# Routing prologue pulled into the end of the mid phase, with the input projections and the SiLU of the first tile reordered

A Trainium2 kernel in raw Bass, reviewed for correctness before it was run.

## The reference

~~~python
import math
import jax, jax.numpy as jnp
from jax import lax
import numpy as np
D_MODEL = 1024
BATCH = 1
SEQ = 512
DEPTH = 2
MIX_WIDTH = D_MODEL
DIFF_HEADS = 4
DIFF_D = D_MODEL // 16
DIFF_DV = 2 * DIFF_D
GLA_HEADS = 4
GLA_DV = D_MODEL // 8
GLA_DK = GLA_DV // 2
GLA_GATE_RANK = 16
GLA_GATE_NORMALIZER = 16.0
GLA_CHUNK = 64
PEER_HEADS = 8
PEER_N_KEYS = 128
PEER_N_EXPERTS = PEER_N_KEYS * PEER_N_KEYS
PEER_D_KEY = 256
PEER_TOPK = 16
PEER_TOKEN_BLOCK = 128
ATTN_Q_BLOCK = 128
RMS_EPS = 1e-6
IN_SIZES = (
    DIFF_HEADS * 2 * DIFF_D,
    DIFF_HEADS * 2 * DIFF_D,
    DIFF_HEADS * DIFF_DV,
    GLA_HEADS * GLA_DK,
    GLA_HEADS * GLA_DK,
    GLA_HEADS * GLA_DV,
    GLA_HEADS * GLA_DV,
    GLA_GATE_RANK,
)
IN_COLS = sum(IN_SIZES)
kernel_name = "hymba_diffattn_gla_peer"
def _split_points():
    pts, acc = [], 0
    for s in IN_SIZES[:-1]:
        acc += s
        pts.append(acc)
    return pts
def rms_norm(x, w):
    xf = x.astype(jnp.float32)
    y = xf * lax.rsqrt(jnp.mean(xf * xf, axis=-1, keepdims=True) + RMS_EPS)
    return (y * w.astype(jnp.float32)).astype(x.dtype)
def diff_attention(q, k, v, q_norm_w, k_norm_w, lam, lam_init, out_norm_w):
    B, T = q.shape[0], q.shape[1]
    q = rms_norm(q, q_norm_w) * (DIFF_D ** -0.5)
    k = rms_norm(k, k_norm_w)
    nb = T // ATTN_Q_BLOCK
    qb = q.reshape(B, nb, ATTN_Q_BLOCK, DIFF_HEADS, 2, DIFF_D).transpose(1, 0, 2, 3, 4, 5)
    kpos = jnp.arange(T)
    def block(args):
        qi, i = args
        s = jnp.einsum('bqhmd,bkhmd->bhmqk', qi, k, preferred_element_type=jnp.float32)
        qpos = i * ATTN_Q_BLOCK + jnp.arange(ATTN_Q_BLOCK)
        mask = kpos[None, :] <= qpos[:, None]
        p = jax.nn.softmax(jnp.where(mask, s, -jnp.inf), axis=-1)
        a = p[:, :, 0] - lam * p[:, :, 1]
        return jnp.einsum('bhqk,bkhe->bqhe', a.astype(v.dtype), v)
    o = lax.map(block, (qb, jnp.arange(nb)))
    o = o.transpose(1, 0, 2, 3, 4).reshape(B, T, DIFF_HEADS, DIFF_DV)
    o = rms_norm(o, out_norm_w) * (1.0 - lam_init)
    return o.reshape(B, T, DIFF_HEADS * DIFF_DV)
def gla_chunked(q, k, v, g_log, out_gate, out_norm_w):
    B, T = q.shape[0], q.shape[1]
    C = GLA_CHUNK
    n = T // C
    out_dtype = v.dtype
    def chunks(a):
        return a.astype(jnp.float32).reshape(B, n, C, GLA_HEADS, a.shape[-1]).transpose(0, 3, 1, 2, 4)
    qc = chunks(q) * (GLA_DK ** -0.5)
    kc, vc, gc = chunks(k), chunks(v), chunks(g_log)
    b = jnp.cumsum(gc, axis=3)
    b_last = b[:, :, :, -1:, :]
    q_dec = qc * jnp.exp(b)
    k_inv = kc * jnp.exp(-b)
    k_dec = kc * jnp.exp(b_last - b)
    causal = jnp.tril(jnp.ones((C, C), dtype=bool))
    A = jnp.where(causal, jnp.einsum('bhnid,bhnjd->bhnij', q_dec, k_inv), 0.0)
    o_intra = jnp.einsum('bhnij,bhnje->bhnie', A, vc)
    U = jnp.einsum('bhncd,bhnce->nbhde', k_dec, vc)
    decay = jnp.exp(b_last[:, :, :, 0, :]).transpose(2, 0, 1, 3)
    def step(S, inp):
        dec, u = inp
        return dec[..., None] * S + u, S
    S0 = jnp.zeros((B, GLA_HEADS, GLA_DK, GLA_DV), jnp.float32)
    _, S_prev = lax.scan(step, S0, (decay, U))
    o_inter = jnp.einsum('bhncd,nbhde->bhnce', q_dec, S_prev)
    o = (o_intra + o_inter).transpose(0, 2, 3, 1, 4).reshape(B, T, GLA_HEADS, GLA_DV)
    o = rms_norm(o, out_norm_w) * jax.nn.silu(out_gate.astype(jnp.float32))
    return o.reshape(B, T, GLA_HEADS * GLA_DV).astype(out_dtype)
def peer(h, w_q, sub_keys, u_tab, v_tab):
    B, T, D = h.shape
    nt = (B * T) // PEER_TOKEN_BLOCK
    hb = h.reshape(nt, PEER_TOKEN_BLOCK, D)
    tb, kk = PEER_TOKEN_BLOCK, PEER_TOPK
    def block(xb):
        q = (xb @ w_q).reshape(tb, PEER_HEADS, 2, PEER_D_KEY // 2)
        s = jnp.einsum('thcd,hckd->thck', q, sub_keys, preferred_element_type=jnp.float32)
        top_s, top_i = lax.top_k(s, kk)
        cand = top_s[:, :, 0, :, None] + top_s[:, :, 1, None, :]
        cand_idx = top_i[:, :, 0, :, None] * PEER_N_KEYS + top_i[:, :, 1, None, :]
        best_s, best_pos = lax.top_k(cand.reshape(tb, PEER_HEADS, kk * kk), kk)
        expert = jnp.take_along_axis(cand_idx.reshape(tb, PEER_HEADS, kk * kk), best_pos, axis=-1)
        gate = jax.nn.softmax(best_s, axis=-1)
        u = u_tab[expert]
        act = jax.nn.gelu(jnp.einsum('td,thkd->thk', xb, u, preferred_element_type=jnp.float32),
                          approximate=False)
        w = (gate * act).astype(xb.dtype)
        return jnp.einsum('thk,thkd->td', w, v_tab[expert])
    return lax.map(block, hb).reshape(B, T, D)
def setup_inputs(seed: int = 0) -> dict:
    key = jax.random.key(seed)
    ks = jax.random.split(key, 20)
    def nrm(k, shape, scale):
        return jax.random.normal(k, shape, jnp.float32) * scale
    return {
        "x": nrm(ks[0], (BATCH, SEQ, D_MODEL), 1.0),
        "attn_norm_w": 1.0 + nrm(ks[1], (DEPTH, D_MODEL), 0.02),
        "w_in": nrm(ks[2], (DEPTH, D_MODEL, IN_COLS), D_MODEL ** -0.5),
        "diff_q_norm_w": 1.0 + nrm(ks[3], (DEPTH, DIFF_D), 0.02),
        "diff_k_norm_w": 1.0 + nrm(ks[4], (DEPTH, DIFF_D), 0.02),
        "lambda_q1": nrm(ks[5], (DEPTH, DIFF_D), 0.1),
        "lambda_k1": nrm(ks[6], (DEPTH, DIFF_D), 0.1),
        "lambda_q2": nrm(ks[7], (DEPTH, DIFF_D), 0.1),
        "lambda_k2": nrm(ks[8], (DEPTH, DIFF_D), 0.1),
        "diff_out_norm_w": 1.0 + nrm(ks[9], (DEPTH, DIFF_DV), 0.02),
        "gla_gate_w2": nrm(ks[10], (DEPTH, GLA_GATE_RANK, GLA_HEADS * GLA_DK), GLA_GATE_RANK ** -0.5),
        "gla_gate_b": nrm(ks[11], (DEPTH, GLA_HEADS * GLA_DK), 0.01),
        "gla_out_norm_w": 1.0 + nrm(ks[12], (DEPTH, GLA_DV), 0.02),
        "w_out": nrm(ks[13], (DEPTH, MIX_WIDTH, D_MODEL), MIX_WIDTH ** -0.5),
        "ffn_norm_w": 1.0 + nrm(ks[14], (DEPTH, D_MODEL), 0.02),
        "peer_w_q": nrm(ks[15], (DEPTH, D_MODEL, PEER_HEADS * PEER_D_KEY), D_MODEL ** -0.5),
        "peer_sub_keys": nrm(ks[16], (DEPTH, PEER_HEADS, 2, PEER_N_KEYS, PEER_D_KEY // 2),
                             (PEER_D_KEY // 2) ** -0.5),
        "peer_u": nrm(ks[17], (DEPTH, PEER_N_EXPERTS, D_MODEL), D_MODEL ** -0.5),
        "peer_v": nrm(ks[18], (DEPTH, PEER_N_EXPERTS, D_MODEL), PEER_HEADS ** -0.5),
    }
def reference(x, attn_norm_w, w_in, diff_q_norm_w, diff_k_norm_w, lambda_q1, lambda_k1,
              lambda_q2, lambda_k2, diff_out_norm_w, gla_gate_w2, gla_gate_b, gla_out_norm_w,
              w_out, ffn_norm_w, peer_w_q, peer_sub_keys, peer_u, peer_v):
    B, T, _ = x.shape
    split_pts = _split_points()
    for l in range(DEPTH):
        h = rms_norm(x, attn_norm_w[l])
        proj = h @ w_in[l]
        d_q, d_k, d_v, g_q, g_k, g_v, g_out, g_lr = jnp.split(proj, split_pts, axis=-1)
        lam_init = 0.8 - 0.6 * math.exp(-0.3 * l)
        lam = (jnp.exp(jnp.sum(lambda_q1[l].astype(jnp.float32) * lambda_k1[l].astype(jnp.float32)))
               - jnp.exp(jnp.sum(lambda_q2[l].astype(jnp.float32) * lambda_k2[l].astype(jnp.float32)))
               + lam_init)
        diff_o = diff_attention(
            d_q.reshape(B, T, DIFF_HEADS, 2, DIFF_D),
            d_k.reshape(B, T, DIFF_HEADS, 2, DIFF_D),
            d_v.reshape(B, T, DIFF_HEADS, DIFF_DV),
            diff_q_norm_w[l], diff_k_norm_w[l], lam, lam_init, diff_out_norm_w[l])
        g_log = jax.nn.log_sigmoid((g_lr @ gla_gate_w2[l] + gla_gate_b[l]).astype(jnp.float32)) \
            / GLA_GATE_NORMALIZER
        gla_o = gla_chunked(
            g_q.reshape(B, T, GLA_HEADS, GLA_DK),
            g_k.reshape(B, T, GLA_HEADS, GLA_DK),
            g_v.reshape(B, T, GLA_HEADS, GLA_DV),
            g_log.reshape(B, T, GLA_HEADS, GLA_DK),
            g_out.reshape(B, T, GLA_HEADS, GLA_DV),
            gla_out_norm_w[l])
        mix = jnp.concatenate([diff_o.astype(x.dtype), gla_o.astype(x.dtype)], axis=-1)
        x = x + mix @ w_out[l]
        h = rms_norm(x, ffn_norm_w[l])
        x = x + peer(h, peer_w_q[l], peer_sub_keys[l], peer_u[l], peer_v[l])
    return x
_drawn_inputs = setup_inputs
def setup_inputs(seed=0):
    import zlib
    import numpy as np
    out = dict(_drawn_inputs(seed))
    spreads = {}
    factors = {'gla_gate_b': 4.12}
    for name, (base, spread) in spreads.items():
        noise = np.random.default_rng([zlib.crc32(name.encode()), seed]).standard_normal(out[name].shape)
        drawn = base * np.exp(spread * noise) if base else spread * noise
        out[name] = __import__('jax').numpy.asarray(drawn.astype(out[name].dtype))
    for name, factor in factors.items():
        out[name] = (out[name] * factor).astype(out[name].dtype)
    return out
~~~

## The kernel before

This version passed the check below.

Parts that the change does not touch are left out, as marked.

~~~python
import math
from contextlib import ExitStack
import concourse.bass as bass
from concourse import mybir
F32 = mybir.dt.float32
U32 = mybir.dt.uint32
BF16 = mybir.dt.bfloat16
ALU = mybir.AluOpType
ACT = mybir.ActivationFunctionType
AX_X = mybir.AxisListType.X
P = 128
EPS = 1e-6
GLA_CHUNK = 64
GATE_NORMALIZER = 16.0
TOPK = 16
HALF = 2
W_COLS = 512
U_RING = 6
V_RING = 6
W_RING = 2
DIAGS = 4
ACT_BANKS = 3
DVE_BANKS = 3
V_EVERY = 4
LEAD = 14
LOWEST = -3.0e38
MASKED = -1.0e30
# ... lines 28 to 33 left out
def trunk(nc, x, attn_norm_w, w_in, q_norm_w, k_norm_w, lq1, lk1, lq2, lk2, diff_norm_w, gate_w2, gate_b,
          gla_norm_w, w_out, ffn_norm_w, w_q, keys_t, peer_u, peer_v, out):
    _, SEQ, D = x.shape
    LAYERS = w_in.shape[0]
    RANK, GK = gate_w2.shape[1:]
    HD = diff_norm_w.shape[1]
    DD = q_norm_w.shape[1]
    QH = D // 2
    HEADS = QH // HD
    GD = GK // HEADS
    PAIRS = HEADS // 2
    KC = D // P
    TILES = SEQ // P
    HALVES = TILES // HALF
    FRONTS = LAYERS * HALVES
    GROUPS = keys_t.shape[2]
    KEYS = keys_t.shape[3]
    PH = GROUPS // 2
    EXPERTS = peer_u.shape[1]
    PROJ_ORDER = (0, 1, 3, 2, 4, 5)
    PROJ = len(PROJ_ORDER)
    GPC = W_COLS // P
    CHUNKS = LAYERS * TILES * PH
    SLOTS = TOPK
    HPC = GPC // 2
    V_DVE = SLOTS // V_EVERY
    V_PE = SLOTS - V_DVE
    HTOK = HALF * P
    SMALL_LOADS = 16 * LAYERS * 11
    u_rows = peer_u.rearrange("l e d -> (l e) d")
    v_rows = peer_v.rearrange("l e d -> (l e) d")
    LAM_INIT = [0.8 - 0.6 * math.exp(-0.3 * l) for l in range(LAYERS)]
    NORM_PARTS = 5
    QK_AT = 2 * 2 * HALF - 1
    QK_FLIP_AT = QK_AT + 8
    LR_AT = QK_AT + 4
    ATTN_AT = QK_FLIP_AT + HALF + 1
    ATTN_STEP = 5
    ATTN_STEPS = HALF * HEADS // 2
    GLA_AT = (LR_AT + 2, LR_AT + 16)
    FINISH_AT = (ATTN_AT + 14, ATTN_AT + 24)
    MIX_AT = (ATTN_AT + 23, FINISH_AT[1] + 5)
    OUT_AT = tuple(p + 2 for p in MIX_AT)
    OUT_STEPS = 2 * D // W_COLS
    STATS_AT = tuple(p + OUT_STEPS for p in OUT_AT)
    MID_STEPS = STATS_AT[1] + 4
    PROJ_STEPS = 2 * PROJ * HALF
    ROUTE_TILE = 5
    ROUTE_STEP = HALF * ROUTE_TILE
    ROUTE_LAG = 7
    QJ = GROUPS // GPC
    QS = GPC // 2 + HALF
    ROUTE_PARTS = QJ * ROUTE_STEP + ROUTE_LAG
    def product_at(p):
        if p < PROJ_STEPS:
            return ("in", *divmod(p // 2, HALF)) if p % 2 == 0 else None
        for i in range(HALF):
            if p in range(OUT_AT[i], OUT_AT[i] + OUT_STEPS, 2):
                return "out", (p - OUT_AT[i]) // 2, i
        return None
    PRODUCT_PARTS = [2 * (product_at(p) is not None) for p in range(MID_STEPS)]
    PARTS = NORM_PARTS + MID_STEPS + sum(PRODUCT_PARTS) + ROUTE_PARTS
    PARTS_ALONE = PARTS - ROUTE_PARTS + ROUTE_LAG + ROUTE_TILE
    tiles = range(HALF)
    groups = [(2 * g, 0, "proj") for g in range(PROJ * HALF)] + [(LR_AT, 1, "lr")]
    groups += [(QK_FLIP_AT + i, 2, "qkT") for i in tiles for _ in range(2)]
    groups += [(ATTN_AT + ATTN_STEP * (s + 1), 3, "aT") for s in range(ATTN_STEPS) for _ in range(2)]
    groups += [(GLA_AT[i] + p, 4 + i, "gla") for i in tiles for p in (4, 4, 7)]
    groups += [(MIX_AT[i], 6, "mixT") for i in tiles for _ in range(2)]
    groups += [(STATS_AT[i] + 2, 7, "h2T") for i in tiles for _ in range(2)]
    act_order = ["hT"] * 2 * HALF + [name for _, _, name in sorted(groups)] + ["route"] * QS * QJ
    ACT_GROUPS = len(act_order)
    groups = [(OUT_AT[i] + 2 * j, 0, "out") for i in tiles for j in range(OUT_STEPS // 2)]
    groups += [(ATTN_AT + ATTN_STEP * s + h, 3, "attn") for s in range(ATTN_STEPS) for h in (0, 0, 1, 1)]
    groups += [(ATTN_AT + ATTN_STEP * (s + 1) + 2, 3, "attn") for s in range(ATTN_STEPS)]
    groups += [(GLA_AT[i] + p, 4 + i, "gla") for i in tiles for p in (0, 9, 9, 10, 12, 12)]
    dve_order = [name for _, _, name in sorted(groups)]
    DVE_GROUPS = len(dve_order)
    ATTN_DONE = tuple(min(4 * (s + 1), 4 * ATTN_STEPS) + s for s in (HEADS // 2, HEADS))
    def up_to(order, name, n):
        return [at for at, other in enumerate(order) if other == name][n - 1] + 1
    def read(k, name, n):
        return k * DVE_GROUPS + up_to(dve_order, name, n)
    def emptied(k, name, n):
        return k * ACT_GROUPS + up_to(act_order, name, n)
    with ExitStack() as ctx:
        def sb(name, shape, dt=F32):
            return ctx.enter_context(nc.sbuf_tensor(name, shape, dt))
        def sem(name):
            return ctx.enter_context(nc.semaphore(name))
        u_ring = sb("u_ring", [P, U_RING, D])
# ... lines 125 to 185 left out
        PICKS = HPC * TOPK
# ... lines 187 to 204 left out
        peer_acc = ctx.enter_context(nc.psum_tensor("peer_acc", [P, D], F32))
        act_bank = [ctx.enter_context(nc.psum_tensor(f"act_bank{i}", [P, 512], F32)) for i in range(ACT_BANKS)]
        dve_bank = [ctx.enter_context(nc.psum_tensor(f"dve_bank{i}", [P, 512], F32)) for i in range(DVE_BANKS)]
# ... lines 208 to 275 left out
        def _(sp):
# ... lines 277 to 282 left out
            def load_w(n, source):
                if n >= W_RING:
                    sp.wait_ge(*used[n - W_RING])
                sp.dma_start(w_ring[:, n % W_RING], source).then_inc(w_loaded[n % W_RING], 16)
            n = 0
            for k in range(FRONTS):
                l = k // HALVES
                w_in_v = w_in[l].rearrange("(c p) n -> p c n", p=P)
                w_out_v = w_out[l].rearrange("(c p) n -> p c n", p=P)
                w_q_v = w_q[l].rearrange("(c p) n -> p c n", p=P)
                sources = [w_in_v[:, :, j * W_COLS:(j + 1) * W_COLS] for j in PROJ_ORDER]
                sources += [w_out_v[:, :, j * W_COLS:(j + 1) * W_COLS] for j in range(D // W_COLS)]
                sources += [w_q_v[:, :, j * W_COLS:(j + 1) * W_COLS] for j in range(GROUPS // GPC)]
                used += [(act_filled, emptied(k, "proj", HALF * (j + 1))) for j in range(PROJ)]
                used += [(dve_filled, read(k, "out", D // W_COLS + j + 1)) for j in range(D // W_COLS)]
                used += [(act_filled, emptied(k, "route", QS * j + GPC // 2)) for j in range(QJ)]
                for j, source in enumerate(sources):
                    load_w(n, source)
                    n += 1
                    if k % HALVES == HALVES - 1 and l + 1 < LAYERS and j == 2:
                        sp.wait_ge(h1_ready, HALF * (k + 1))
                        sp.dma_start(norm_w[:, 0, :], attn_norm_w[l + 1].partition_broadcast(P)).then_inc(attn_w_loaded, 16)
                    if k % HALVES == 0 and l > 0 and j == 2:
                        sp.wait_ge(h2_ready, HALF * k)
                        sp.dma_start(norm_w[:, 1, :], ffn_norm_w[l].partition_broadcast(P)).then_inc(ffn_w_loaded, 16)
                        sp.wait_ge(act_filled, ACT_GROUPS * k)
                        sp.dma_start(keysT[:], keys_t[l]).then_inc(keys_loaded, 16)
                    if k == 0 and j == 1:
                        small = 0
# ... lines 312 to 327 left out
                        sp.dma_start(norm_w[:, 1, :], ffn_norm_w[0].partition_broadcast(P)).then_inc(ffn_w_loaded, 16)
                        sp.dma_start(keysT[:], keys_t[0]).then_inc(keys_loaded, 16)
                        for t0 in range(HALF, TILES, HALF):
                            load_x(t0)
# ... lines 332 to 336 left out
        def _(pool):
# ... lines 338 to 375 left out
            for c in range(-1, CHUNKS):
# ... lines 377 to 380 left out
                for s in range(SLOTS):
# ... lines 382 to 386 left out
                    if c >= 0:
                        n = c * SLOTS + s
                        if n >= V_RING:
                            old_c, old_s = divmod(n - V_RING, SLOTS)
                            pool.wait_ge(v_added if by_vector(old_s) else v_used, v_count(old_c, old_s))
                        gather(v_rows, v_ring, V_RING, v_landed, c, s)
        @block.scalar
        def _(act):
            count = Count()
            def link(ins):
                ins.then_inc(act_step, 1)
                act.wait_ge(act_step, count.next("step"))
            def bank():
                n = count.next("bank")
                act.wait_ge(act_filled, n)
                return act_bank[(n - 1) % ACT_BANKS]
            def empty(to, cols=512, rows=P):
                b = bank()
                nc.scalar.activation(to, b[0:rows, 0:cols], ACT.Copy).then_inc(act_emptied, 1)
            def rsqrt_seed(cols, width):
                link(nc.scalar.activation(seed_ln[:, cols], sq[:, cols], ACT.Ln, bias=eps_c[:], scale=1.0 / width))
# ... lines 408 to 411 left out
            def empty_hT(i):
                for g in range(2):
                    empty(hT[:, 4 * g:4 * g + 4, i * P:(i + 1) * P])
            act.wait_ge(consts_ready, 1)
            def front(k):
                l, t0 = k // HALVES, (k % HALVES) * HALF
                for p in range(NORM_PARTS):
                    if p < HALF:
                        if l == 0:
                            act.wait_ge(x_loaded[t0 + p], 16)
                        else:
                            act.wait_ge(peer_added, (l - 1) * TILES + t0 + p + 1)
                        stats(t0 + p, p)
                    if p >= 3:
                        empty_hT(p - 3)
                    yield
                for p in range(MID_STEPS):
                    j, i = divmod(p // 2, HALF)
                    if p == 1 and k:
                        act.wait_ge(routed, k * QJ * HALF)
                    if p % 2 == 1 and j < PROJ:
                        source = PROJ_ORDER[j]
                        if source < 2:
                            empty(dqk[:, i, source * QH:(source + 1) * QH])
                        elif source == 2:
                            empty(v_nat[:, t0 + i, :])
                        else:
                            empty(gla_in[:, i, (source - 3) * W_COLS:(source - 2) * W_COLS])
                    for _ in range(PRODUCT_PARTS[p]):
                        yield
                    if p == LR_AT + 1:
                        empty(lrT[0:RANK, :], HTOK, RANK)
                    i = p - QK_FLIP_AT - 1
                    if 0 <= i < HALF:
                        empty(qT[:, :, i * P:(i + 1) * P])
                        empty(kT[:, :, (t0 + i) * P:(t0 + i + 1) * P])
                    if p in (QK_AT + 1, QK_AT + 3):
                        i = (p - QK_AT) // 2
                        if i:
                            act.wait_ge(sums_ready, count.next("sums"))
                        act.wait_ge(act_emptied, emptied(k, "proj", 2 * HALF))
                        nc.scalar.activation(square[:], dqk[:, i, :], ACT.Square).then_inc(squares_ready, 1)
                    if p == QK_AT + 5:
                        act.wait_ge(sums_ready, count.next("sums"))
                        rsqrt_seed(slice(0, HALF * 4 * HEADS), DD)
                    if p == QK_AT + 6 and k == 0:
                        act.wait_ge(prep_ready, 1)
                        nc.scalar.activation(lam_sum[:], lam_sum[:], ACT.Exp).then_inc(lam_exp, 1)
                    attend(t0, p - ATTN_AT)
                    for i in range(HALF):
                        linear(k, t0, i, p - GLA_AT[i])
                    for i in range(HALF):
                        finish(k, i, p - FINISH_AT[i])
                        if p == MIX_AT[i] + 1:
                            empty_hT(i)
                        if p == STATS_AT[i]:
                            act.wait_ge(dve_emptied, read(k, "out", D // W_COLS * (i + 1)))
                            stats(t0 + i, i)
                        if p == STATS_AT[i] + 3:
                            empty_hT(i)
                    yield
                for p in range(ROUTE_PARTS):
                    j, part = divmod(p, ROUTE_STEP)
                    if j < QJ and part in (2, 4):
                        empty(qpT[:, j % 2, part - 2:part, :])
                    if j < QJ and part == 6:
                        if j >= 2:
                            act.wait_ge(routed, (k * QJ + j - 1) * HALF)
                        for i in range(HALF):
                            empty(scores[:, i, j % 2])
                    n, part = divmod(p - ROUTE_LAG, ROUTE_TILE)
                    if n >= 0 and part == 3:
                        act.wait_ge(gate_arg, k * QJ * HALF + n + 1)
                        nc.scalar.activation(expo, expo, ACT.Exp).then_inc(gate_exp, 1)
                    yield
            def attend(t0, at):
                step, part = divmod(at, ATTN_STEP)
                if part == 1 and 0 < step <= ATTN_STEPS:
                    i, hg = divmod(step - 1, HEADS // 2)
                    keys = (t0 + i + 1) * P
                    for h in (2 * hg, 2 * hg + 1):
                        empty(aT[:, h, 0:keys], keys)
                if part == 3 and 0 <= step < ATTN_STEPS:
                    keys = (t0 + step // (HEADS // 2) + 1) * P
                    act.wait_ge(scores_ready, count.next("scores"))
                    for m in range(4):
                        ins = nc.scalar.activation(probs[:, m, 0:keys], probs[:, m, 0:keys], ACT.Exp,
                                                   bias=neg_max[:, m:m + 1], accum_out=row_sum[:, m:m + 1])
                    ins.then_inc(exp_ready, 1)
            def linear(k, t0, i, part):
                qd, ki, kdc, sil, qkiT = gla_scratch(t0)
                g_log = gates_of[i][1]
                if part == 2:
                    act.wait_ge(dve_emptied, read(k, "gla", 6 * i + 1))
                    link(nc.scalar.activation(g_log, g_log, ACT.Exp, scale=-1.0))
                    nc.scalar.activation(g_log, g_log, ACT.Ln, bias=one_c[:]).then_inc(soft_ready, 1)
                if part == 5:
                    b = bank()
                    nc.scalar.activation(qd, b[:, 0:GK], ACT.Exp)
                    nc.scalar.activation(ki, b[:, 0:GK], ACT.Exp, scale=-1.0)
                    nc.scalar.activation(kdc[:, 0, :], b[:, GK:2 * GK], ACT.Exp).then_inc(act_emptied, 1)
                    b = bank()
                    nc.scalar.activation(decay[:].rearrange("p a c -> p (a c)"), b[:, 0:4],
                                         ACT.Exp).then_inc(act_emptied, 1)
                if part == 8:
                    empty(qkiT)
                if part == 11:
                    act.wait_ge(act_emptied, emptied(k, "proj", PROJ * HALF))
                    if i:
                        act.wait_ge(mix_ready, k * HALF + i)
                    nc.scalar.activation(sil, gla_in[:, i, 2 * W_COLS:3 * W_COLS], ACT.Exp,
                                         scale=-1.0).then_inc(silu_ready, 1)
            def finish(k, i, part):
                if part == 0:
                    act.wait_ge(dve_emptied, max(read(k, "gla", 6 * (i + 1)),
                                                 read(k, "attn", ATTN_DONE[i])))
                    nc.scalar.activation(square[:], mix[:, i, :], ACT.Square).then_inc(squares_ready, 1)
                if part == 2:
                    act.wait_ge(sums_ready, count.next("sums"))
                    rsqrt_seed(slice(0, 2 * HEADS), HD)
            def begin(c):
                act.wait_ge(u_used, (c + 1) * SLOTS)
                nc.scalar.activation(acts[:, c % 2, :], dots[:, c % 2, :], ACT.Gelu).then_inc(act_ready, 1)
            def slot_v(c, s):
                if s == 0:
                    act.wait_ge(wts_ready, c + 1)
                if by_vector(s):
                    return
                n = v_count(c, s) - 1
                if n >= DIAGS:
                    act.wait_ge(v_used, n - DIAGS + 1)
                nc.scalar.activation(diag[:, n % DIAGS, :], ident[:], ACT.Copy,
                                     scale=wts[:, c % 2, s:s + 1]).then_inc(diag_ready, 1)
            interleave(front, lambda c, s: None, slot_v, begin)
        @block.vector
        def _(dve):
            count = Count()
            def link(ins):
                ins.then_inc(dve_step, 1)
                dve.wait_ge(dve_step, count.next("step"))
            def tell(ins, sem, name):
                ins.then_inc(sem, 1)
                dve.wait_ge(sem, count.next(name))
            def bank():
                n = count.next("bank")
                dve.wait_ge(dve_filled, n)
                return dve_bank[(n - 1) % DVE_BANKS]
            def release(ins):
                tell(ins, dve_emptied, "emptied")
            def rsqrt(cols, width):
                dve.wait_ge(seed_ready, count.next("seed"))
                nc.vector.tensor_scalar(ms[:, cols], sq[:, cols], 1.0 / width, EPS, ALU.mult, ALU.add)
                link(nc.vector.tensor_tensor(rs[:, cols], seed[:, cols], seed[:, cols], ALU.mult))
# ... lines 565 to 603 left out
            def front(k):
# ... lines 605 to 615 left out
                for p in range(MID_STEPS):
# ... lines 617 to 624 left out
                    if p in (QK_AT + 2, QK_AT + 4):
                        i = (p - QK_AT) // 2 - 1
                        dve.wait_ge(squares_ready, count.next("squares"))
                        tell(nc.vector.tensor_reduce(sq[:, i * n:(i + 1) * n],
                                                     square[:].rearrange("p (g d) -> p g d", d=DD),
# ... lines 630 to 643 left out
                    if p == QK_AT + 9 and k == 0:
                        dve.wait_ge(lam_exp, 1)
                        link(nc.vector.tensor_tensor(neg_lam[:], lam_sum[:, 1, :], lam_sum[:, 0, :], ALU.subtract))
                        for ll in range(LAYERS):
# ... lines 648 to 650 left out
                    for i in range(HALF):
                        linear(k, t0, i, p - GLA_AT[i])
                    for i in range(HALF):
                        finish(l, t0, i, p - FINISH_AT[i])
                        if p == STATS_AT[i] + 1:
                            dve.wait_ge(ffn_w_loaded, 16 * (l + 1))
                            norm(h2[:, t0 + i, :], t0 + i, i, norm_w[:, 1, :], h2_ready, "h2")
                    yield
                for p in range(ROUTE_PARTS):
                    n, part = divmod(p - ROUTE_LAG, ROUTE_TILE)
                    if n >= 0:
                        j, i = divmod(n, HALF)
                        route(k, l, t0, i, j, part)
                    yield
            def attend(k, l, t0, at):
                step, part = divmod(at, ATTN_STEP)
                keys = (t0 + step // (HEADS // 2) + 1) * P
                now = 0 <= step < ATTN_STEPS
                if at == 1:
                    dve.wait_ge(act_emptied, emptied(k, "qkT", 2 * HALF))
                if part in (1, 2) and now:
                    for m in (2 * part - 2, 2 * part - 1):
# ... lines 673 to 682 left out
                if part == 4 and now:
                    dve.wait_ge(exp_ready, count.next("exp"))
                    link(nc.vector.reciprocal(row_inv[:], row_sum[:]))
                    for h in range(2):
# ... lines 687 to 697 left out
            def linear(k, t0, i, part):
# ... lines 699 to 705 left out
                if part == 3:
                    dve.wait_ge(soft_ready, count.next("soft"))
                    tell(nc.vector.tensor_tensor(g_log, z, g_log, ALU.subtract), g_ready, "g")
                if part == 6:
                    dve.wait_ge(act_emptied, emptied(k, "gla", 3 * i + 2))
                    for c in (1, 0):
                        link(nc.vector.scalar_tensor_tensor(out=kdc[:, c, :], in0=kdc[:, 0, :],
# ... lines 713 to 724 left out
                if part in (11, 13):
                    c = (part - 11) // 2
                    b = bank()
                    if c == 1:
                        dve.wait_ge(dve_filled, count.n["bank"] + 1)
                    for pair in range(PAIRS):
                        for s in range(2):
# ... lines 732 to 734 left out
                                out=state[rows, (c + 1) % 2, pair, cols], in0=state[rows, c, pair, cols],
                                scalar=decay[rows, pair, c:c + 1],
                                in1=b[rows, pair * 2 * HD + s * HD:pair * 2 * HD + (s + 1) * HD],
                                op0=ALU.mult, op1=ALU.add)
                    release(ins)
                if part == 13:
                    b = bank()
                    release(nc.vector.tensor_copy(mix[:, i, QH:D], b[:]))
                    link(nc.vector.tensor_tensor(sil, sil, gla_in[:, i, 2 * W_COLS:3 * W_COLS], ALU.mult))
                if part == 12:
                    dve.wait_ge(silu_ready, count.next("silu"))
                    link(nc.vector.tensor_scalar_add(sil, sil, 1.0))
                    link(nc.vector.reciprocal(sil, sil))
            def finish(l, t0, i, part):
                sil = gla_scratch(t0)[3]
                if part == 1:
                    dve.wait_ge(squares_ready, count.next("squares"))
                    tell(nc.vector.tensor_reduce(sq[:, 0:2 * HEADS], square[:].rearrange("p (g d) -> p g d", d=HD),
                                                 op=ALU.add, axis=AX_X), sums_ready, "sums")
# ... lines 754 to 762 left out
            def route(k, l, t0, i, j, part):
# ... lines 764 to 767 left out
                flat = pick.rearrange("p (n a) -> p n a", a=TOPK)
                four = pick.rearrange("p (h n a) -> p h n a", h=HPC, a=TOPK)
                def looked_up(c):
                    link(nc.vector.tensor_tensor(flat, over(pos_f[:, c, :], PICKS, TOPK),
                                                 each(iota[:], PICKS, TOPK), ALU.is_equal))
                    link(nc.vector.tensor_tensor(four, four, fs[:, :, c, :].unsqueeze(2).to_broadcast(square_of),
                                                 ALU.mult))
                    link(nc.vector.tensor_reduce(sel[:, c, :], flat, op=ALU.add, axis=AX_X))
                if part == 0:
                    dve.wait_ge(act_emptied, emptied(k, "route", QS * j + GPC // 2 + i + 1))
                    first8(scores[:, i, j % 2], top_s, top_i, GPC)
                if part == 1:
                    next8(scores[:, i, j % 2], top_s, top_i, GPC)
                    link(nc.vector.tensor_copy(top_f, top_i))
                    tops = top_s.rearrange("p (h c) k -> p h c k", c=2)
                    link(nc.vector.tensor_tensor(cand.rearrange("p h (a b) -> p h a b", b=TOPK),
                                                 tops[:, :, 0, :].unsqueeze(3).to_broadcast(square_of),
                                                 tops[:, :, 1, :].unsqueeze(2).to_broadcast(square_of), ALU.add))
                if part == 2:
# ... lines 787 to 795 left out
                if part == 4:
                    looked_up(1)
                    dve.wait_ge(gate_exp, (k * QJ + j) * HALF + i + 1)
                    link(nc.vector.tensor_reduce(gsum[:], expo, op=ALU.add, axis=AX_X))
                    link(nc.vector.reciprocal(gsum[:], gsum[:]))
# ... lines 801 to 805 left out
            def add_tile(tile):
                dve.wait_ge(v_used, (tile + 1) * PH * V_PE)
                v = xs[:, tile % TILES, :]
                tell(nc.vector.tensor_tensor(v, v, peer_acc[:], ALU.add), peer_added, "peer_added")
            def begin(c):
                if c % PH == 0 and c > 0:
                    add_tile(c // PH - 1)
                tile, head = divmod(c, PH)
                dve.wait_ge(act_ready, c + 1)
                tell(nc.vector.tensor_tensor(wts[:, c % 2, :], acts[:, c % 2, :], gates[:, tile % TILES, head, :],
                                             ALU.mult), wts_ready, "wts")
            def slot_u(c, s):
                tile, n = c // PH, c * SLOTS + s
                dve.wait_ge(u_landed[n % U_RING], 16 * (n // U_RING + 1))
                row = u_ring[:, n % U_RING, :]
                tell(nc.vector.scalar_tensor_tensor(
# ... lines 822 to 835 left out
        def _(pe):
            count = Count()
            weights = [0]
            def fill_act():
                n = count.next("act")
                if n > ACT_BANKS:
                    pe.wait_ge(act_emptied, n - ACT_BANKS)
                return act_bank[(n - 1) % ACT_BANKS]
            def fill_dve():
                n = count.next("dve")
                if n > DVE_BANKS:
                    pe.wait_ge(dve_emptied, n - DVE_BANKS)
                return dve_bank[(n - 1) % DVE_BANKS]
            def all_emptied():
                pe.wait_ge(act_emptied, count.n["act"])
            def flip(blocks):
                b = fill_act()
                for j, block_ in enumerate(blocks):
                    ins = nc.tensor.transpose(b[:, j * P:(j + 1) * P], block_, ident[:])
                ins.then_inc(act_filled, 1)
            def next_weights():
                n = weights[0]
                weights[0] += 1
                pe.wait_ge(w_loaded[n % W_RING], 16 * (n // W_RING + 1))
                return w_ring[:, n % W_RING]
            def flip_tile(source):
                for g in range(2):
                    flip([source[:, (4 * g + j) * P:(4 * g + j + 1) * P] for j in range(4)])
            def product(b, i, w, half):
                for c in range(half * KC // 2, (half + 1) * KC // 2):
                    ins = nc.tensor.matmul(b[:], hT[:, c, i * P:(i + 1) * P], w[:, c, :],
                                           start=(c == 0), stop=(c == KC - 1))
                return ins
            pe.wait_ge(consts_ready, 1)
            def front(k):
                l, t0 = k // HALVES, (k % HALVES) * HALF
                for p in range(NORM_PARTS):
                    if 2 <= p < 2 + HALF:
                        pe.wait_ge(h1_ready, k * HALF + p - 1)
                        flip_tile(h1[:, p - 2, :])
                    yield
                all_emptied()
                w_of_out = []
                for p in range(MID_STEPS):
                    if product_at(p):
                        kind, j, i = product_at(p)
                        if kind == "in":
                            if i == 0:
                                w = next_weights()
                            b, filled = fill_act(), act_filled
                        else:
                            if i == 0:
                                w_of_out.append(next_weights())
                            w = w_of_out[j]
                            if j == 0:
                                pe.wait_ge(act_emptied, emptied(k, "mixT", 2 * (i + 1)))
                            b, filled = fill_dve(), dve_filled
                        product(b, i, w, 0)
                        yield
                        product(b, i, w, 1).then_inc(filled, 1)
                        yield
                    if p == LR_AT:
                        pe.wait_ge(small_loaded, SMALL_LOADS)
                        b_lr = fill_act()
                        for c in range(KC):
                            ins = nc.tensor.matmul(b_lr[0:RANK, 0:HTOK], w_lr[:, l, c, :], hT[:, c, :],
                                                   start=(c == 0), stop=(c == KC - 1))
                        ins.then_inc(act_filled, 1)
                    i = p - QK_FLIP_AT
                    if 0 <= i < HALF:
                        pe.wait_ge(qk_ready, k * HALF + i + 1)
                        for j in range(2):
                            flip([dqk[:, i, j * QH + h * P:j * QH + (h + 1) * P] for h in range(HEADS)])
                    attend(k, t0, p - ATTN_AT)
                    for i in range(HALF):
                        linear(k, l, t0, i, p - GLA_AT[i])
                    for i in range(HALF):
                        if p == MIX_AT[i]:
                            pe.wait_ge(mix_ready, k * HALF + i + 1)
                            flip_tile(mix[:, i, :])
                        if p == STATS_AT[i] + 2:
                            pe.wait_ge(h2_ready, k * HALF + i + 1)
                            flip_tile(h2[:, t0 + i, :])
                    yield
                all_emptied()
                pe.wait_ge(keys_loaded, 16 * (l + 1))
                for p in range(ROUTE_PARTS):
                    j, part = divmod(p, ROUTE_STEP)
                    if j < QJ and part < GPC:
                        if part == 0:
                            w = next_weights()
                        g, s = divmod(part, 2)
                        if s == 0:
                            b = fill_act()
                        for c in range(KC):
                            ins = nc.tensor.matmul(b[:, s * HTOK:(s + 1) * HTOK], w[:, c, part * P:(part + 1) * P],
                                                   hT[:, c, :], start=(c == 0), stop=(c == KC - 1))
                        if s == 1:
                            ins.then_inc(act_filled, 1)
                    if j < QJ and part == GPC + 1:
                        all_emptied()
                        for i in range(HALF):
                            b = fill_act()
                            for g in range(GPC):
                                ins = nc.tensor.matmul(b[:, g * P:(g + 1) * P], qpT[:, j % 2, g, i * P:(i + 1) * P],
                                                       keysT[:, GPC * j + g, :], start=True, stop=True)
                            ins.then_inc(act_filled, 1)
                    yield
            def attend(k, t0, at):
                step, part = divmod(at, ATTN_STEP)
                last_i, last_hg = divmod(step - 1, HEADS // 2)
                last_tile = t0 + last_i
                after = 0 < step <= ATTN_STEPS
                if part == 0 and after:
                    pe.wait_ge(a_ready, k * ATTN_STEPS + step)
                    for h in range(2):
                        flip([probs[:, 2 * h, j * P:(j + 1) * P] for j in range(last_tile + 1)])
                if at == 0:
                    pe.wait_ge(act_emptied, emptied(k, "qkT", 2 * HALF))
                if part < 2 and 0 <= step < ATTN_STEPS:
                    i, hg = divmod(step, HEADS // 2)
                    keys = (t0 + i + 1) * P
                    h = 2 * hg + part
                    for m in range(2):
                        rows = slice(m * DD, (m + 1) * DD)
                        b = fill_dve()
                        nc.tensor.matmul(b[:, 0:keys], qT[rows, h, i * P:(i + 1) * P], kT[rows, h, 0:keys],
                                         start=True, stop=True).then_inc(dve_filled, 1)
                if part == 2 and after:
                    pe.wait_ge(act_emptied, emptied(k, "aT", 2 * step))
                    b = fill_dve()
                    for h in range(2):
# ... lines 968 to 973 left out
            def linear(k, l, t0, i, part):
                T = k * HALF + i
                qd, ki, kdc, _, qkiT = gla_scratch(t0)
                g_log = gates_of[i][1]
                if part == 0:
                    pe.wait_ge(act_emptied, emptied(k, "lr", 1))
                    b = fill_dve()
                    nc.tensor.matmul(b[:, 0:GK], lrT[:, i * P:(i + 1) * P], w_gate[:, l, :],
                                     start=True, stop=True).then_inc(dve_filled, 1)
                if part == 4:
                    pe.wait_ge(g_ready, T + 1)
                    b = fill_act()
                    nc.tensor.matmul(b[:, 0:GK], tri[:], g_log, start=True, stop=True)
                    nc.tensor.matmul(b[:, GK:2 * GK], suffix[:], g_log, start=True, stop=True).then_inc(act_filled, 1)
                    b = fill_act()
                    for pair in range(PAIRS):
                        ins = nc.tensor.matmul(b[:, 2 * pair:2 * pair + 2], g_log[:, pair * P:(pair + 1) * P], in_chunk[:],
                                               start=True, stop=True)
                    ins.then_inc(act_filled, 1)
                if part == 7:
                    pe.wait_ge(gla_ready, T + 1)
# ... lines 995 to 1044 left out
_NAMES = ["x", "attn_norm_w", "w_in", "diff_q_norm_w", "diff_k_norm_w", "lambda_q1", "lambda_k1", "lambda_q2",
          "lambda_k2", "diff_out_norm_w", "gla_gate_w2", "gla_gate_b", "gla_out_norm_w", "w_out", "ffn_norm_w",
          "peer_w_q", "peer_sub_keys", "peer_u", "peer_v"]
def kernel(**inputs):
# ... lines 1049 to 1054 left out
    for name in _NAMES:
# ... lines 1056 to 1061 left out
        args.append(nc.dram_tensor(f"in_{name}", a.shape, _mybir.dt.from_np(a.dtype), kind="ExternalInput").ap())
    shape = tuple(inputs["x"].shape)
    args.append(nc.dram_tensor("out_0", shape, _mybir.dt.float32, kind="ExternalOutput").ap())
# ... lines 1065 to 1068 left out
~~~

## The change

The first routing query and key-score products are split by token tile. Tile 0's pair now runs inside the mid phase as soon as its normalised transpose is ready, so the vector engine's top-k starts at once instead of after a seven-part lag. Later routing rounds keep their distance through `ROUTE_LEAD`. The GLA output gate is projected before the GLA values, so the first tile's SiLU exponential can be issued earlier, and broad `all_emptied()` waits become waits on the exact bank group needed.

~~~diff
--- before.py
+++ after.py
@@ -49,9 +49,9 @@
     GROUPS = keys_t.shape[2]
     KEYS = keys_t.shape[3]
     PH = GROUPS // 2
     EXPERTS = peer_u.shape[1]
-    PROJ_ORDER = (0, 1, 3, 2, 4, 5)
+    PROJ_ORDER = (0, 1, 3, 2, 5, 4)
     PROJ = len(PROJ_ORDER)
     GPC = W_COLS // P
     CHUNKS = LAYERS * TILES * PH
     SLOTS = TOPK
@@ -79,30 +79,33 @@
     MID_STEPS = STATS_AT[1] + 4
     PROJ_STEPS = 2 * PROJ * HALF
     ROUTE_TILE = 5
     ROUTE_STEP = HALF * ROUTE_TILE
-    ROUTE_LAG = 7
+    ROUTE_LEAD = 7
     QJ = GROUPS // GPC
     QS = GPC // 2 + HALF
-    ROUTE_PARTS = QJ * ROUTE_STEP + ROUTE_LAG
+    ROUTE_PARTS = QJ * ROUTE_STEP
+    QUERY_AT = STATS_AT[1]
+    SIL_AT = (7, 11)
     def product_at(p):
         if p < PROJ_STEPS:
             return ("in", *divmod(p // 2, HALF)) if p % 2 == 0 else None
         for i in range(HALF):
             if p in range(OUT_AT[i], OUT_AT[i] + OUT_STEPS, 2):
                 return "out", (p - OUT_AT[i]) // 2, i
-        return None
+        return ("query", 0, 0) if p == QUERY_AT else None
     PRODUCT_PARTS = [2 * (product_at(p) is not None) for p in range(MID_STEPS)]
     PARTS = NORM_PARTS + MID_STEPS + sum(PRODUCT_PARTS) + ROUTE_PARTS
-    PARTS_ALONE = PARTS - ROUTE_PARTS + ROUTE_LAG + ROUTE_TILE
+    PARTS_ALONE = PARTS - ROUTE_PARTS + ROUTE_TILE
     tiles = range(HALF)
     groups = [(2 * g, 0, "proj") for g in range(PROJ * HALF)] + [(LR_AT, 1, "lr")]
     groups += [(QK_FLIP_AT + i, 2, "qkT") for i in tiles for _ in range(2)]
     groups += [(ATTN_AT + ATTN_STEP * (s + 1), 3, "aT") for s in range(ATTN_STEPS) for _ in range(2)]
     groups += [(GLA_AT[i] + p, 4 + i, "gla") for i in tiles for p in (4, 4, 7)]
     groups += [(MIX_AT[i], 6, "mixT") for i in tiles for _ in range(2)]
     groups += [(STATS_AT[i] + 2, 7, "h2T") for i in tiles for _ in range(2)]
-    act_order = ["hT"] * 2 * HALF + [name for _, _, name in sorted(groups)] + ["route"] * QS * QJ
+    groups += [(QUERY_AT, 0, "route"), (QUERY_AT + 2, 1, "route")]
+    act_order = ["hT"] * 2 * HALF + [name for _, _, name in sorted(groups)] + ["route"] * (QS * QJ - 2)
     ACT_GROUPS = len(act_order)
     groups = [(OUT_AT[i] + 2 * j, 0, "out") for i in tiles for j in range(OUT_STEPS // 2)]
     groups += [(ATTN_AT + ATTN_STEP * s + h, 3, "attn") for s in range(ATTN_STEPS) for h in (0, 0, 1, 1)]
     groups += [(ATTN_AT + ATTN_STEP * (s + 1) + 2, 3, "attn") for s in range(ATTN_STEPS)]
@@ -111,8 +114,12 @@
     DVE_GROUPS = len(dve_order)
     ATTN_DONE = tuple(min(4 * (s + 1), 4 * ATTN_STEPS) + s for s in (HEADS // 2, HEADS))
     def up_to(order, name, n):
         return [at for at, other in enumerate(order) if other == name][n - 1] + 1
+    def queried(j):
+        return QS * j + GPC // 2 if j else 3
+    def scored(j, i):
+        return QS * j + GPC // 2 + i + 1 if j else 2 * (i + 1)
     def read(k, name, n):
         return k * DVE_GROUPS + up_to(dve_order, name, n)
     def emptied(k, name, n):
         return k * ACT_GROUPS + up_to(act_order, name, n)
@@ -294,9 +301,9 @@
                 sources += [w_out_v[:, :, j * W_COLS:(j + 1) * W_COLS] for j in range(D // W_COLS)]
                 sources += [w_q_v[:, :, j * W_COLS:(j + 1) * W_COLS] for j in range(GROUPS // GPC)]
                 used += [(act_filled, emptied(k, "proj", HALF * (j + 1))) for j in range(PROJ)]
                 used += [(dve_filled, read(k, "out", D // W_COLS + j + 1)) for j in range(D // W_COLS)]
-                used += [(act_filled, emptied(k, "route", QS * j + GPC // 2)) for j in range(QJ)]
+                used += [(act_filled, emptied(k, "route", queried(j))) for j in range(QJ)]
                 for j, source in enumerate(sources):
                     load_w(n, source)
                     n += 1
                     if k % HALVES == HALVES - 1 and l + 1 < LAYERS and j == 2:
@@ -436,10 +443,14 @@
                         elif source == 2:
                             empty(v_nat[:, t0 + i, :])
                         else:
                             empty(gla_in[:, i, (source - 3) * W_COLS:(source - 2) * W_COLS])
+                    if p == QUERY_AT + 1:
+                        empty(qpT[:, 0, :, 0:P])
                     for _ in range(PRODUCT_PARTS[p]):
                         yield
+                    if p == QUERY_AT + 3:
+                        empty(scores[:, 0, 0])
                     if p == LR_AT + 1:
                         empty(lrT[0:RANK, :], HTOK, RANK)
                     i = p - QK_FLIP_AT - 1
                     if 0 <= i < HALF:
@@ -470,18 +481,22 @@
                         if p == STATS_AT[i] + 3:
                             empty_hT(i)
                     yield
                 for p in range(ROUTE_PARTS):
-                    j, part = divmod(p, ROUTE_STEP)
-                    if j < QJ and part in (2, 4):
+                    if p == 2:
+                        empty(qpT[:, 0, :, P:2 * P])
+                    if p == 4:
+                        empty(scores[:, 1, 0])
+                    j, part = divmod(p + ROUTE_LEAD, ROUTE_STEP)
+                    if 0 < j < QJ and part in (2, 4):
                         empty(qpT[:, j % 2, part - 2:part, :])
-                    if j < QJ and part == 6:
+                    if 0 < j < QJ and part == 6:
                         if j >= 2:
                             act.wait_ge(routed, (k * QJ + j - 1) * HALF)
                         for i in range(HALF):
                             empty(scores[:, i, j % 2])
-                    n, part = divmod(p - ROUTE_LAG, ROUTE_TILE)
-                    if n >= 0 and part == 3:
+                    n, part = divmod(p, ROUTE_TILE)
+                    if part == 3:
                         act.wait_ge(gate_arg, k * QJ * HALF + n + 1)
                         nc.scalar.activation(expo, expo, ACT.Exp).then_inc(gate_exp, 1)
                     yield
             def attend(t0, at):
@@ -514,10 +529,10 @@
                     nc.scalar.activation(decay[:].rearrange("p a c -> p (a c)"), b[:, 0:4],
                                          ACT.Exp).then_inc(act_emptied, 1)
                 if part == 8:
                     empty(qkiT)
-                if part == 11:
-                    act.wait_ge(act_emptied, emptied(k, "proj", PROJ * HALF))
+                if part == SIL_AT[i]:
+                    act.wait_ge(act_emptied, emptied(k, "proj", HALF * (PROJ - 1)))
                     if i:
                         act.wait_ge(mix_ready, k * HALF + i)
                     nc.scalar.activation(sil, gla_in[:, i, 2 * W_COLS:3 * W_COLS], ACT.Exp,
                                          scale=-1.0).then_inc(silu_ready, 1)
@@ -656,12 +671,11 @@
                             dve.wait_ge(ffn_w_loaded, 16 * (l + 1))
                             norm(h2[:, t0 + i, :], t0 + i, i, norm_w[:, 1, :], h2_ready, "h2")
                     yield
                 for p in range(ROUTE_PARTS):
-                    n, part = divmod(p - ROUTE_LAG, ROUTE_TILE)
-                    if n >= 0:
-                        j, i = divmod(n, HALF)
-                        route(k, l, t0, i, j, part)
+                    n, part = divmod(p, ROUTE_TILE)
+                    j, i = divmod(n, HALF)
+                    route(k, l, t0, i, j, part)
                     yield
             def attend(k, l, t0, at):
                 step, part = divmod(at, ATTN_STEP)
                 keys = (t0 + step // (HEADS // 2) + 1) * P
@@ -740,9 +754,9 @@
                 if part == 13:
                     b = bank()
                     release(nc.vector.tensor_copy(mix[:, i, QH:D], b[:]))
                     link(nc.vector.tensor_tensor(sil, sil, gla_in[:, i, 2 * W_COLS:3 * W_COLS], ALU.mult))
-                if part == 12:
+                if part == SIL_AT[i] + 1:
                     dve.wait_ge(silu_ready, count.next("silu"))
                     link(nc.vector.tensor_scalar_add(sil, sil, 1.0))
                     link(nc.vector.reciprocal(sil, sil))
             def finish(l, t0, i, part):
@@ -773,9 +787,9 @@
                     link(nc.vector.tensor_tensor(four, four, fs[:, :, c, :].unsqueeze(2).to_broadcast(square_of),
                                                  ALU.mult))
                     link(nc.vector.tensor_reduce(sel[:, c, :], flat, op=ALU.add, axis=AX_X))
                 if part == 0:
-                    dve.wait_ge(act_emptied, emptied(k, "route", QS * j + GPC // 2 + i + 1))
+                    dve.wait_ge(act_emptied, emptied(k, "route", scored(j, i)))
                     first8(scores[:, i, j % 2], top_s, top_i, GPC)
                 if part == 1:
                     next8(scores[:, i, j % 2], top_s, top_i, GPC)
                     link(nc.vector.tensor_copy(top_f, top_i))
@@ -878,9 +892,17 @@
                 w_of_out = []
                 for p in range(MID_STEPS):
                     if product_at(p):
                         kind, j, i = product_at(p)
-                        if kind == "in":
+                        if kind == "query":
+                            pe.wait_ge(act_emptied, emptied(k, "h2T", 2))
+                            w = next_weights()
+                            b = fill_act()
+                            query(b, w, 0, slice(0, 2))
+                            yield
+                            query(b, w, 0, slice(2, 4)).then_inc(act_filled, 1)
+                            yield
+                        elif kind == "in":
                             if i == 0:
                                 w = next_weights()
                             b, filled = fill_act(), act_filled
                         else:
@@ -889,12 +911,13 @@
                             w = w_of_out[j]
                             if j == 0:
                                 pe.wait_ge(act_emptied, emptied(k, "mixT", 2 * (i + 1)))
                             b, filled = fill_dve(), dve_filled
-                        product(b, i, w, 0)
-                        yield
-                        product(b, i, w, 1).then_inc(filled, 1)
-                        yield
+                        if kind != "query":
+                            product(b, i, w, 0)
+                            yield
+                            product(b, i, w, 1).then_inc(filled, 1)
+                            yield
                     if p == LR_AT:
                         pe.wait_ge(small_loaded, SMALL_LOADS)
                         b_lr = fill_act()
                         for c in range(KC):
@@ -912,17 +935,28 @@
                     for i in range(HALF):
                         if p == MIX_AT[i]:
                             pe.wait_ge(mix_ready, k * HALF + i + 1)
                             flip_tile(mix[:, i, :])
+                        if p == QUERY_AT + 2 and i == 0:
+                            pe.wait_ge(keys_loaded, 16 * (l + 1))
+                            pe.wait_ge(act_emptied, emptied(k, "route", 1))
+                            score(0, 0)
                         if p == STATS_AT[i] + 2:
                             pe.wait_ge(h2_ready, k * HALF + i + 1)
                             flip_tile(h2[:, t0 + i, :])
                     yield
-                all_emptied()
-                pe.wait_ge(keys_loaded, 16 * (l + 1))
                 for p in range(ROUTE_PARTS):
-                    j, part = divmod(p, ROUTE_STEP)
-                    if j < QJ and part < GPC:
+                    if p == 0:
+                        pe.wait_ge(act_emptied, emptied(k, "h2T", 2 * HALF))
+                        b = fill_act()
+                        query(b, w, 1, slice(0, 2))
+                    if p == 1:
+                        query(b, w, 1, slice(2, 4)).then_inc(act_filled, 1)
+                    if p == 3:
+                        pe.wait_ge(act_emptied, emptied(k, "route", 3))
+                        score(0, 1)
+                    j, part = divmod(p + ROUTE_LEAD, ROUTE_STEP)
+                    if 0 < j < QJ and part < GPC:
                         if part == 0:
                             w = next_weights()
                         g, s = divmod(part, 2)
                         if s == 0:
@@ -931,17 +965,25 @@
                             ins = nc.tensor.matmul(b[:, s * HTOK:(s + 1) * HTOK], w[:, c, part * P:(part + 1) * P],
                                                    hT[:, c, :], start=(c == 0), stop=(c == KC - 1))
                         if s == 1:
                             ins.then_inc(act_filled, 1)
-                    if j < QJ and part == GPC + 1:
-                        all_emptied()
+                    if 0 < j < QJ and part == GPC + 1:
+                        pe.wait_ge(act_emptied, emptied(k, "route", queried(j)))
                         for i in range(HALF):
-                            b = fill_act()
-                            for g in range(GPC):
-                                ins = nc.tensor.matmul(b[:, g * P:(g + 1) * P], qpT[:, j % 2, g, i * P:(i + 1) * P],
-                                                       keysT[:, GPC * j + g, :], start=True, stop=True)
-                            ins.then_inc(act_filled, 1)
+                            score(j, i)
                     yield
+            def query(b, w, i, groups_):
+                for g in range(groups_.start, groups_.stop):
+                    for c in range(KC):
+                        ins = nc.tensor.matmul(b[:, g * P:(g + 1) * P], w[:, c, g * P:(g + 1) * P],
+                                               hT[:, c, i * P:(i + 1) * P], start=(c == 0), stop=(c == KC - 1))
+                return ins
+            def score(j, i):
+                b = fill_act()
+                for g in range(GPC):
+                    ins = nc.tensor.matmul(b[:, g * P:(g + 1) * P], qpT[:, j % 2, g, i * P:(i + 1) * P],
+                                           keysT[:, GPC * j + g, :], start=True, stop=True)
+                ins.then_inc(act_filled, 1)
             def attend(k, t0, at):
                 step, part = divmod(at, ATTN_STEP)
                 last_i, last_hg = divmod(step - 1, HEADS // 2)
                 last_tile = t0 + last_i
~~~

## The check

The check is the build for the chip, then a run in the instruction-level simulator with its race detector on. The run must end, and the outputs must be finite and agree with the reference within bounds. The ways it can end:

A. it passes
B. a data race: two accesses to the same memory (SBUF, PSUM or DRAM) that nothing orders, a PSUM bank conflict among them
C. a semaphore race: a wait that different increments can meet, or an increment or clear that is not ordered with a wait and can change what the wait sees
D. deadlock or hang: instructions wait on each other for ever, whether the build finds the cycle, the simulator stops, or the run times out
E. NaN or inf turns up in an output or on the way
F. wrong values: finite, but they differ from the reference by more than the check allows
G. a read of memory that was never written or still holds another tile's data, or an access out of bounds
H. the build refuses the kernel: no space, an operand or instruction that the hardware rules do not allow, or a check of the builder such as low-precision accumulation
I. the chip stops the program with an error

## The review, before the run

With the given shapes, `QUERY_AT = STATS_AT[1] = 53`, `MID_STEPS = 57`, `QS = QJ = 4` and `ROUTE_PARTS = 40`.

**Bank order, PE against ACT.** This is the largest risk, because both sides count banks blindly.
- PE fills two h2T banks at step 49, the tile 0 query at 53, `score(0, 0)` at 55, then two h2T banks at 55. The score is issued at `i == 0`, before the flips at `i == 1`.
- ACT empties h2T at 50, `qpT[:, 0, :, 0:P]` at 54, `scores[:, 0, 0]` at 56, then `empty_hT(1)` at 56.
- The sorted keys (49,7), (53,0), (55,1), (55,7) give the same order.
- In routing, PE fills the tile 1 query at parts 0–1 and `score(0, 1)` at 3, then round 1 from 3. ACT empties at 2, 4, 5, 7, 9.
- `ACT_GROUPS` stays 59, with 2+14 route entries.

**Counts.**
- Route positions are query0 = 1, score0 = 2, query1 = 3, score1 = 4, round 1 queries = 5–6 and scores = 7–8.
- `scored(0, i)` = 2, 4; `queried(0)` = 3; `queried(1)` = 6; `scored(1, i)` = 7, 8. All match.

**hT.**
- Query 0 waits `emptied(k, "h2T", 2)`, and query 1 and later rounds wait for all four.
- ACT writes tile 1's columns while query 0 reads tile 0's, so they are disjoint.

**qpT and scores.**
- Each score waits for its query's emptying.
- Overwrites of qpT follow a PE fill issued after the last read.
- Scores reuse across fronts is held by the `routed` wait at step 1. Reuse in rounds 2 and 3 is held by `(k * QJ + j - 1) * HALF`.
- If these buffers share storage with attention or GLA inputs, those are dead by about step 48. ACT at 54 is ordered after them through `act_filled` and the `dve_emptied` wait at 53.

**Weights and keys.**
- `w` survives from step 53 to routing part 1, and its slot is freed only at route fill 3.
- The load it needs waits only for the out product at 49, so there is no cycle.
- `keys_loaded` is now awaited before the first score. Reloading still waits `ACT_GROUPS * k`.

**Progress.** Every new wait points to an earlier part.
- PE 55 needs ACT 54; routing 0 needs ACT 56.
- DVE part 0 needs route 2 (ACT 56); DVE part 5 needs route 4 (ACT part 4).
- The ACT gate wait at part 3 needs only DVE's work on tile 0.
- PE and ACT both yield 5+57+34+40 = 136 times. `PARTS - PARTS_ALONE` is 35, as before.

**Projection order.**
- g_out is now groups 9–10, and the SiLU waits `HALF * (PROJ - 1)` = 10, so its input is complete.
- g_v for tile 0 becomes proj 11, key (20,0). That precedes the third GLA bank at (20,4), so PE's necessary wait for `qkiT` covers it. Tile 1 runs much later.

**SiLU at part 7.**
- `silu_ready` is still raised once per tile, and DVE consumes it at part 8 for tile 0 and part 12 for tile 1.
- Sharing `sil` with qd/ki is ruled out. Tile 1's qd is written at step 32, while tile 0's `sil` is still live until its finish.
- `qkiT` and `kdc` were already live beside `sil` in the old schedule.
- Tile 1 keeps its `mix_ready` wait.

**PSUM and numerics.**
- `query` finishes each accumulation group before the next starts in the bank, so clearing written-bits loses nothing.
- The sum over `c` keeps its order, so top-k picks are unchanged.
- Output shape `[P, 4, 128]` from a 512-column bank is already used for hT.

**Least trusted place:** the omitted vector-engine lines at the start of the mid loop. If they treat any late `product_at(p - 1)` as an out product, the new "query" entry would make DVE wait on a bank never filled. The kind tag makes a proper test likely. An omitted use of `ROUTE_LAG` is the other unseen risk.

A 84%, B 5%, C 1%, D 5%, E 0.5%, F 2%, G 1%, H 1%, I 0.5%.

Forecast: A

## The result

The version passed the check.

## Which parts matter

Each of these was run through the same check:

- the change without its part at lines 777 to 896 (from `dve.wait_ge(act_emptied, emptied(k, "route", QS * j + GPC // 2 + i + 1`) of the kernel before: failed with a data race ("RaceCondition: Single-core race (core 0) / READ(hT) without proper synchronization with prior op WRITE(hT) which is Activation instruction #86, but this READ is only synchronized with Activation instructions through #85. / Prior Instruction I-8611 : ACT Activation wait:S[act_filled]>=40 out=[dt.float32@hT_set:[[2048, 128], [256, 4], [1, 128]]] in=[dt.float32@act_bank0_set:[[512, 128], [1, 512]], 0, 1, 0] func=ActivationFunctionType.Copy  update:S[act_emptied]++1")

## Why

The pass is decided by the run of the whole change. One run with a part left out shows one hand-over that needs protecting; that part holds the whole query branch, and its wait was not left out alone.

**Tile 0's query reading `hT`.** ACT groups in one front count as hT 1–4, then the projections, lr, qkT, gla, aT and mixT up to 39. After those come h2T of tile 0 at 40 and 41, query 0 at 42, score 0 at 43, h2T of tile 1 at 44 and 45, query 1 at 46 and score 1 at 47. `pe.wait_ge(act_emptied, emptied(k, "h2T", 2))` therefore waits for 41.

With lines 777 to 896 left out, kind `"query"` falls into the old `else` branch. Its only wait on ACT is for mixT, and the out product of step 49 had already waited for 39. The reported prior write is `wait:S[act_filled]>=40`, from `act_bank0`, into `hT`. Group 40 is bank (40 − 1) % 3 = 0, the first half of tile 0's h2T. The read is synchronised only through the ACT instruction before it. The wait for 41 closes exactly this gap.

That part also holds the new `scored(j, i)` wait, but the race does not show that it is needed. The old expression gives positions 3 and 4 for j = 0, counts 46 and 47, against the 43 and 47 required. For tile 0 it asks for a larger count than necessary and for tile 1 exactly as now, so it would never pass too early (not run alone); whether tile 0's wait would still be reached in time is a separate question, since ACT makes emptying 46 only in routing part 2.

**Weight slot.** Query 0 and query 1 read the same `w`, the second in routing parts 0 and 1. `queried(0)` returns 3, so the slot is released at fill 46, the end of query 1. The old value 2 would release it at fill 43, before those reads, and the load two sources later could overwrite it (not run).

**Bank order.** PE and ACT pick banks by count alone. At step 55 PE issues `score(0, 0)` under `i == 0` and the flips under `i == 1`. ACT empties `scores[:, 0, 0]` before `empty_hT(1)`. The keys (55,1) and (55,7) agree with both. Swapping one side only would make all three emptyings read the wrong bank (not run).

**SiLU.** With `PROJ_ORDER = (0, 1, 3, 2, 5, 4)`, g_out is projections 9 and 10, emptied at steps 17 and 19. Tile 0's exponential runs at 13 + 7 = 20 and waits for projection 10. Under the old order, g_out of tile 0 would be emptied at 21, after the read. Under the old count of 12, ACT at step 20 would wait for emptyings that stand later in its own code, at 21 and 23, and would never reach them (neither run). Each tile still raises and consumes `silu_ready` once.

**`scores` and `qpT`.** `act.wait_ge(routed, k * QJ * HALF)` at step 1 covers reuse from one front to the next. Round 2 waits for both tiles of round 0. Tile 1's `qpT` columns are disjoint from those `score(0, 0)` reads.

**PSUM.** `query` finishes all `c` for one `g` before starting the next. By the Trainium skill's PSUM page, a starting matmul clears written-bits over the whole bank, so two sums left open there would lose data.

**Not settled.** The vector engine's early mid-loop lines and the scratch layout are left out. The pass says they tolerate the change, not by which line. No other part was run separately.

## On a chip

No chip run is shown. Top-k picks follow small score differences, and the Trainium skill's ScalarE page reports `exp` off by up to 165 ULP on silicon, so a near-tie could choose another expert if the simulator computes activations differently; nothing shown says whether it does.

## The review in hindsight

The forecast was right. The step closest to the evidence is "Query 0 waits `emptied(k, "h2T", 2)`": the run without that part failed with a race on `hT` at just this hand-over. The bank list for steps 49 to 56 and the positions "query0 = 1, score0 = 2, query1 = 3, score1 = 4" also hold when recounted, and so does "its slot is freed only at route fill 3".

The place given least trust, the left-out vector-engine lines and any other use of `ROUTE_LAG`, turned out harmless. The printed code could not show that; the run did.

There is no real flaw. "All match" is right. It could have added that the old `scored` expression gives 46 for tile 0, later than the 43 required, and the same 47 for tile 1. Of the changed counts, `queried(0)` is the one whose old value would have been too small.

## What to carry to other kernels

When work is pulled ahead of a broad wait such as `all_emptied()`, name for each moved read the exact producer group it needs and count its position in the shared order. Here, leaving out the early query's own branch and its wait for group 41 left PE covered only to 39, and the race appeared at group 40. When several consumers share one counted semaphore, recount every release as well as every wait, and ask of each changed number whether its old value was too early, only late, or so late that an engine would wait for its own later instructions, as the SiLU's old count of 12 would have done.
